# A change to a kernel

A Trainium2 kernel in raw Bass. Each change is traced through the code before it is run; then its result is given, and at the end why.

## The inputs

From the reference program:

~~~python
D_MODEL = 1024
BATCH = 1
SEQ = 256
DEPTH = 1
CHUNK = 64
Q_BLOCK = 128
HEAD_DIM = 64
H_DIFF = 4
H_FOX = 6
H_CHUNK = 6
N_PREV_CHUNKS = 8
REL_CLIP = 128
D_FF = 2816
CONV_WIDTH = 3
PLE_DIM = 256
EPS = 1e-6
NEG_INF = -1e30
W_DIFF = H_DIFF * HEAD_DIM
W_FOX = H_FOX * HEAD_DIM
W_CHUNK = H_CHUNK * HEAD_DIM
MIX_WIDTH = W_DIFF + W_FOX + W_CHUNK
IN_SIZES = (W_DIFF,) * 5 + (W_FOX,) * 3 + (H_FOX,) + (W_CHUNK,) * 3
IN_COLS = sum(IN_SIZES)
IN_SPLITS = tuple(int(c) for c in np.cumsum(IN_SIZES)[:-1])
ALIBI_SLOPES = tuple(2.0 ** (-8.0 * (h + 1) / H_DIFF) for h in range(H_DIFF))
DEPTH_2 = 2
MEM_LEN = 256
N_EVEN = (DEPTH_2 + 1) // 2
N_ODD = DEPTH_2 // 2
MLSTM_HEADS = 4
MLSTM_DQK = 64
MLSTM_DV = 128
MLSTM_CHUNK = 64
GATE_SOFTCAP = 15.0
SB_HEADS = 4
SB_DH = 128
SB_BLOCK = 128
GDN_HEADS = 8
GDN_DK = 128
GDN_DV = 128
GDN_CONV = 4
GDN_CHUNK = 64
XA_HEADS = 4
XA_DH = D_MODEL // XA_HEADS
D_FF_2 = 4 * D_MODEL
ML_QK = MLSTM_HEADS * MLSTM_DQK
AB_OUT = ML_V + SB_W
def setup_inputs(seed=0):
    out = dict(first_inputs(seed))
    for name, value in second_inputs(seed + 1).items():
        if name != "x":
            out[name + "_2"] = value
    return out
def setup_inputs(seed=0):
    import zlib
    import numpy as np
    out = dict(_drawn_inputs(seed))
    spreads = {}
    factors = {'rel_bias': 5.333,
     'conv_b': 3.318,
     'ln_ple': 5.499,
     'mix_norm_2': 3.103,
     'ab_b_i_2': 8.0,
     'ab_head_gain_2': 8.0,
     'c_head_gain_2': 8.0,
     'xa_norm_2': 8.0,
     'mem_norm_2': 8.0,
     'mlp_norm_2': 2.761,
     'final_norm_2': 2.856}
    for name, (base, spread) in spreads.items():
        noise = np.random.default_rng([zlib.crc32(name.encode()), seed]).standard_normal(out[name].shape)
        drawn = base * np.exp(spread * noise) if base else spread * noise
        out[name] = jnp.asarray(drawn.astype(out[name].dtype))
    for name, factor in factors.items():
        out[name] = (out[name] * factor).astype(out[name].dtype)
    return out
~~~

## The kernel

This version passes the check below. Parts that the changes do not touch are left out, as marked.

~~~python
from contextlib import ExitStack
import concourse.bass as bass
from concourse import mybir
P = 128
T = 256
TT = T // P
D = 1024
DC = D // P
EPS = 1e-6
BIG = 1e30
RING = 4
UNIT = 2048
PART = UNIT // 2
# ... lines 14 to 28 left out
def weight_plan():
# ... lines 30 to 36 left out
    def keys(l, *pieces):
        for i in pieces:
            c0, tiles = KEY_PIECES[l][i]
            plan.append((f"xk{l}_{i}", f"xa_wk{l}", "cols" if tiles == 2 else "half", c0 * P))
# ... lines 41 to 43 left out
    plan.append(("fg", "gates", "half", 0))
# ... lines 45 to 60 left out
    plan.append(("ab_g", "gates", "half", 128))
# ... lines 62 to 65 left out
    for l in range(2):
        if l:
            keys(1, 1)
            plan.append(("c_g", "gates", "half", 256))
# ... lines 70 to 82 left out
def build_two_blocks(nc, I, out):
# ... lines 84 to 86 left out
    for n, (stage, _w, kind, _at) in enumerate(plan):
        first_unit.setdefault(stage, n)
        first_part.append(len(unit_of))
        unit_of.extend([n] * (1 if kind == "half" else 2))
    first_part.append(len(unit_of))
    with ExitStack() as ctx:
# ... lines 93 to 96 left out
        X = sb("resid", [P, TT, D])
        HN = sb("normed", [P, TT, D])
# ... lines 99 to 113 left out
        ln_cols = sb("ln_cols", [P, 10, DC])
# ... lines 115 to 123 left out
        rstd = sb("rstd", [P, 2])
# ... lines 125 to 128 left out
        PS = ctx.enter_context(nc.psum_tensor("ps", [P, 8, 512], F32))
        G, A = 0, 4
        def view(first, shape, parts=P, of=None):
# ... lines 132 to 134 left out
            v = (arena if of is None else of)[0:parts, first:first + n]
# ... lines 136 to 162 left out
        s_hn_act = sem("normed_first_half")
        s_hn_dve = sem("normed_second_half")
        s_tp = sem("transposed")
        s_th = sem("turned_hi")
        s_tl = sem("turned_lo")
        s_acc = sem("rows_product_done")
        s_out = sem("out_stored")
        S = {}
# ... lines 171 to 188 left out
        def weights_sp(sp, start, end):
            for n, (stage, w, kind, at) in enumerate(plan[start:end], start):
# ... lines 191 to 193 left out
                W = I[w]
                if kind == "half":
                    dst = raw[:, slot, 0:PART].rearrange("p (c n) -> p c n", c=DC)
                    src = W[:, at:at + P].rearrange("(c p) n -> p c n", p=P)
                elif kind == "cols":
                    dst = raw[:, slot, :].rearrange("p (c n) -> p c n", c=DC)
                    src = W[:, at:at + 256].rearrange("(c p) n -> p c n", p=P)
                else:
                    k, per, c0, width = at
                    dst = raw[:, slot, 0:per * width].rearrange("p (c n) -> p c n", c=per)
                    src = W[k * P:(k + per) * P, c0:c0 + width].rearrange("(c p) n -> p c n", p=P)
                if n == 0:
                    sp.dma_start(dst[:, :, 0:P], src[:, :, 0:P]).then_inc(s_first_part, 16)
                    dst, src = dst[:, :, P:256], src[:, :, P:256]
                sp.dma_start(dst, src).then_inc(s_unit[slot], 16)
        def part_views(p):
# ... lines 210 to 214 left out
            if plan[n][2] == "half":
# ... lines 216 to 220 left out
        def split(eng, upto):
            who = "act" if eng is act else "dve"
            for p in range(split_n[who], min(upto + 1, len(unit_of))):
                r, h, l = part_views(p)
                n = unit_of[p]
                if eng is act:
# ... lines 227 to 232 left out
                    act.activation(h, r, ACT.Copy).then_inc(s_hi, 1)
                else:
                    dve.wait_ge(s_hi, p + 1)
                    dve.tensor_tensor(l, r, h.bitcast(F32), ALU.subtract).then_inc(s_lo, 1)
# ... lines 237 to 239 left out
        def split_through(eng, stage, more):
            split(eng, last_part(stage) + more)
        def cols_part(n, f, rhs, bank, ready=None):
# ... lines 243 to 253 left out
        def cols_unit(stage, u, rhs, bank, free=None, ready=None):
# ... lines 255 to 259 left out
        def cols_done(eng, stage, u, more=3):
            last = first_part[first_unit[stage] + u + 1] - 1
            if eng is act or eng is dve:
                split(eng, last + more)
            eng.wait_ge(s_used, last + 1)
# ... lines 265 to 272 left out
        def rows_done(eng, stage, b, more=2):
            banks, before = ROWS[stage]
            split_through(eng, stage, more)
            if b < banks - 1:
                eng.wait_ge(s_acc, before + b + 1)
            else:
                eng.wait_ge(s_used, last_part(stage) + 1)
        def rows_product(stage, lhs, chunks, width=D, base=G, ready=None, free=None, free_tile=None, banks=None,
# ... lines 281 to 283 left out
            if banks is None:
# ... lines 285 to 327 left out
        def half(h):
            return slice(512 * h, 512 * (h + 1))
# ... lines 330 to 333 left out
        def norm_stats_act(i, src, ready, scaled=None):
            for t in range(TT):
                for h in range(2):
                    ready(act, 2 * t + h)
                    act.activation(HN[:, t, half(h)], src[:, t, half(h)], ACT.Square,
# ... lines 339 to 345 left out
                act.activation(rstd[:, t:t + 1], lnv[:, t:t + 1], ACT.Exp, scale=-0.5).then_inc(s_rstd, 1)
            if scaled:
                scaled(1)
        def first_norm_act():
            act.wait_ge(s_x_in[0], 16)
            for h in range(2):
                act.activation(HN[:, 0, half(h)], X[:, 0, half(h)], ACT.Square,
                               accum_out=stat[:, h:h + 1]).then_inc(s_stat, 1)
            for t in range(TT):
                if t == 0:
                    act.wait_ge(s_stat, 2)
                act.wait_ge(s_mean0, t + 1)
                act_then(act.activation(lnv[:, t:t + 1], stat[:, 2 * t + 1:2 * t + 2], ACT.Ln,
# ... lines 359 to 365 stand in the diff
            dve.wait_ge(s_x_in[1], 16)
            for h in range(2):
                x = X[:, 1, half(h)]
                dve_then(dve.tensor_tensor_reduce(out=HN[:, 1, half(h)], in0=x, in1=x, scale=1.0, scalar=0.0,
                                                  op0=ALU.mult, op1=ALU.add, accum_out=stat[:, 2 + h:3 + h]))
                if h == 0:
                    first_half_dve(0, 0)
            dve.tensor_scalar(mean0[:, 1:2], stat[:, 2:3], 1.0 / D, EPS, ALU.mult, ALU.add).then_inc(s_mean0, 1)
# ... lines 374 to 380 stand in the diff
                ready(act, 2 * t + h)
                act.activation(HN[:, t, half(h)], X[:, t, half(h)], ACT.Square,
                               accum_out=stat[:, 2 * t + h:2 * t + h + 1]).then_inc(s_stat, 1)
            act.wait_ge(s_stat, 4 * i + 2 * t + 2)
            act.wait_ge(s_mean0, 2 * i + t + 1)
            act_then(act.activation(lnv[:, t:t + 1], stat[:, 2 * t + 1:2 * t + 2], ACT.Ln,
                                    bias=mean0[:, t:t + 1], scale=1.0 / D))
            act.activation(rstd[:, t:t + 1], lnv[:, t:t + 1], ACT.Exp, scale=power).then_inc(s_rstd, 1)
        def raw_turn_act(i, m, gain, ready, power, between=None, before=None):
# ... lines 390 to 392 left out
            turn_act(m, HT, gain, between)
            raw_stats_act(i, 1, ready, power)
        def raw_turn_dve(i, m, gain, between=None):
            turn_dve(m, HT, gain, between)
# ... lines 397 to 404 left out
        def turn_half_pe(m, h, ready):
            for t in range(TT):
                ready(t, h)
                for c in range(4 * h, 4 * h + 4):
                    mm = pe.transpose(PS[:, turn_bank(m) + c // 2, (c % 2) * T + t * P:(c % 2) * T + (t + 1) * P],
                                      X[:, t, c * P:(c + 1) * P], ident[:, :])
                    if t == TT - 1 and c % 2:
                        mm.then_inc(s_tp, 1)
        HN_BEFORE = {0: 0, 1: 2, 2: 4, 4: 6, 5: 8, 7: 10, 8: 12}
# ... lines 414 to 420 stand in the diff
            if ready:
                ready(dve, 1)
                first_half_dve(i, 0)
                ready(dve, 3)
            for t in range(TT):
# ... lines 426 to 432 stand in the diff
        TURN_BANK = {3: G, 5: G, 7: G, 11: G}
        def turn_bank(m):
            return TURN_BANK.get(m, A)
        def turn_pe(m, src, ready, free=None):
            if free:
                free()
            for t in range(TT):
                for c in range(DC):
                    if c % 4 == 0:
                        ready(t, c // 4)
                    mm = pe.transpose(PS[:, turn_bank(m) + c // 2, (c % 2) * T + t * P:(c % 2) * T + (t + 1) * P],
                                      src[:, t, c * P:(c + 1) * P], ident[:, :])
                    if t == TT - 1 and c % 2:
                        mm.then_inc(s_tp, 1)
# ... lines 447 to 487 stand in the diff
            def ready(eng, b):
                if b == 0:
                    split_through(eng, SUMMED[r - 1], 2)
                eng.wait_ge(s_x, sum_at(r, b // 2, b % 2))
            return ready
        WB = (0, 1, 3, 2)
        SUM_BANKS = {"w_out": WB, "down": range(A, A + 4), "ab_out": (2, 3, 0, 1),
                     "c_out": (0, 1, 4, 5)}
        def resid_add_dve(stage, i, scaled_by=None, ahead_of_last=None):
            first = stage in ("xo0", "xo1")
            for n in range(4):
# ... lines 499 to 502 left out
                x = X[:, b // 2, half(b % 2)]
                if scaled_by is None:
                    dve.tensor_tensor(x, PS[:, SUM_BANKS.get(stage, range(4))[b], :], x, ALU.add).then_inc(s_x, 1)
                else:
                    dve.wait_ge(s_rstd, 2 * scaled_by + 2)
                    dve.scalar_tensor_tensor(out=x, in0=PS[:, G + b, :], scalar=rstd[:, b // 2:b // 2 + 1], in1=x,
# ... lines 509 to 525 left out
        MIX = HN[:, :, :].rearrange("p t d -> p (t d)")
# ... lines 527 to 530 left out
        def early_sp(sp):
            for t in range(TT):
                sp.dma_start(X[:, t, :], I["x"][t * P:(t + 1) * P, :]).then_inc(s_x_in[t], 16)
            for dst, src in ((ln_cols[:, :, :], I["ln_cols"].rearrange("p (a b) -> p a b", a=10)),
                             (qk_cols[:, :], I["qk_cols"])):
                sp.dma_start(dst, src).then_inc(s_early, 16)
# ... lines 537 to 540 left out
        def small_sp(sp):
            for dst, src in ((gate_p[:, :], I["gate_p"]),
# ... lines 543 to 546 left out
                sp.dma_start(dst, src).then_inc(s_small, 16)
# ... lines 548 to 612 left out
        def lam_dve():
            dve.wait_ge(named("lam_exp"), 1)
            dve_then(dve.tensor_tensor(lam[:, 4:5], lam[:, 3:4], lam[:, 2:3], ALU.subtract))
# ... lines 616 to 651 left out
        def mix_pe():
# ... lines 653 to 668 left out
                    for i, (x, w) in enumerate(((HT[0], wh), (HT[0], wl), (HT[1], wh))):
                        mm = pe.matmul(PS[:, q % 3, t * T:(t + 1) * T], x[:, k, t * P:(t + 1) * P], w[:, c:c + 256],
                                       start=(k == 0 and i == 0), stop=(k == DC - 1 and i == 2))
                    if t and k % 4 == 3:
                        mm.then_inc(s_used, 1)
            def squares(u, s):
                pe.wait_ge(named("qk_sq"), u + 1)
                if u >= 1:
# ... lines 677 to 683 stand in the diff
                    pe.wait_ge(named("sub_rs"), 1)
                pe.matmul(PS[:, SQB, :], halves[:, :], SQ[:, u % 2, :], start=True, stop=True).then_inc(named("qk_ss"), 1)
            def scores(b):
                qt, kt, _bias, kind, _c, m = PAIRS[b]
# ... lines 688 to 694 stand in the diff
                    if b - 2 in WEIGHED:
                        pe.wait_ge(named("at_pt"), weighed_before(b - 2) + 1)
                    else:
                        pe.wait_ge(named("at_low"), b - 1)
                s0 = pair_banks(b)
                for t, c0, nk in ((0, 0, P), (1, P, T)):
                    for h in range(2):
# ... lines 702 to 710 left out
            def turn(b):
# ... lines 712 to 735 left out
            def after(s):
# ... lines 737 to 750 left out
                if s in TURN_AT:
                    turn(TURN_AT[s])
            for s, (q, f) in enumerate(SLOTS):
# ... lines 754 to 760 left out
                if s == 7:
                    turn_pe(1, HN, norm_ready_pe(1))
# ... lines 763 to 778 left out
        def mix_act():
# ... lines 780 to 789 left out
            def value(q, j):
                act.wait_ge(s_used, first_part[q + 1])
                act.activation(V1[:, :, 256 * j:256 * (j + 1)], PS[:, q % 3, :].rearrange("p (t n) -> p t n", t=TT),
                               ACT.Copy).then_inc(named("v_a"), 1)
# ... lines 794 to 807 left out
            def turned_p(b):
# ... lines 809 to 814 left out
                act.activation(PT[:, b % 2, :, :], PS[:, s0:s0 + 2, 0:384], ACT.Copy).then_inc(named("at_pt"), 1)
            def out_high(b):
                n = weighed_before(b)
                act.wait_ge(named("at_pv"), n + 1)
                act.activation(om_t(0, PAIRS[b][4]), PS[:, pv_bank(b), 0:T], ACT.Copy).then_inc(named("om_th"), 1)
# ... lines 820 to 828 left out
            def sub_high():
                act.wait_ge(named("sub_t"), 1)
                act.activation(OMT[0], TD.rearrange("p (c n) -> p c n", c=2), ACT.Copy).then_inc(named("sub_th"), 1)
# ... lines 832 to 859 left out
        def mix_dve():
# ... lines 861 to 867 left out
            def fg_signs(s, q):
# ... lines 869 to 872 left out
                dve.scalar_tensor_tensor(out=FG[:, 2, :], in0=FG[:, 1, :], scalar=2.0, in1=FG[:, 0, :],
                                         op0=ALU.mult, op1=ALU.subtract).then_inc(named("fg_z"), 1)
# ... lines 875 to 881 left out
            def fg_sums():
                dve.wait_ge(named("fg_ln"), 1)
                dve_then(dve.tensor_tensor(FG[:, 0, :], FG[:, 1, :], FG[:, 2, :], ALU.subtract))
# ... lines 885 to 932 left out
            def out_low(b):
# ... lines 934 to 938 left out
                else:
                    dve.wait_ge(named("om_th"), weighed_before(b) - 1)
                    dve.tensor_tensor(om_t(1, c), o, om_t(0, c).bitcast(F32),
                                      ALU.subtract).then_inc(named("at_o"), 1)
# ... lines 943 to 946 left out
            def sub_low():
                dve.wait_ge(named("sub_th"), 1)
                dve.tensor_tensor(OMT[1], TD.rearrange("p (c n) -> p c n", c=2), OMT[0].bitcast(F32),
                                  ALU.subtract).then_inc(named("sub_tl"), 1)
# ... lines 951 to 1002 left out
        def up_act():
# ... lines 1004 to 1008 left out
            def high(j):
                act.wait_ge(named("up_g"), j + 1)
                act.activation(GT[0][:, 2 * j:2 * j + 2, :], GF[:, j % 2, :, :], ACT.Copy).then_inc(named("up_gh"), 1)
# ... lines 1012 to 1027 left out
        def up_dve():
            def low(j):
                dve.wait_ge(named("up_gh"), j + 1)
                dve.tensor_tensor(GT[1][:, 2 * j:2 * j + 2, :], GF[:, j % 2, :, :],
                                  GT[0][:, 2 * j:2 * j + 2, :].bitcast(F32), ALU.subtract).then_inc(named("up_gl"), 1)
# ... lines 1033 to 1077 left out
        def ple_p_act():
            act.wait_ge(named("p_turned"), 1)
            act.activation(PTT[0], PS[:, A + 3, :].rearrange("p (c n) -> p c n", c=2), ACT.Copy).then_inc(named("p_t"), 1)
        def ple_p_dve():
            dve.wait_ge(named("p_t"), 1)
            dve.tensor_tensor(PTT[1], PS[:, A + 3, :].rearrange("p (c n) -> p c n", c=2), PTT[0].bitcast(F32),
                              ALU.subtract).then_inc(named("p_l"), 1)
# ... lines 1085 to 1092 left out
        def ple_proj_act():
            for b in range(4):
                rows_done(act, "ple_proj", b)
                act.activation(PP[:, b // 2, half(b % 2)], PS[:, G + b, :], ACT.Copy).then_inc(named("ple_pp"), 1)
        def ple_act():
            for b in range(4):
                rows_done(act, "ple_gate", b)
                act.wait_ge(s_rstd, 2 * 3 + 2)
                act.activation(SG[:, b // 2, half(b % 2)], PS[:, G + b, :], ACT.Sigmoid,
                               scale=rstd[:, b // 2:b // 2 + 1]).then_inc(named("ple_sg"), 1)
        def ple_dve():
            for b in range(4):
                rows_done(dve, "ple_gate", b)
                dve.wait_ge(named("ple_sg"), b + 1)
                dve_then(dve.tensor_tensor(PG[:, b % 2, :], PP[:, b // 2, half(b % 2)], SG[:, b // 2, half(b % 2)],
                                           ALU.mult))
                x = X[:, b // 2, half(b % 2)]
# ... lines 1110 to 1140 left out
        def ab_pe():
# ... lines 1142 to 1187 left out
            def weigh(n):
# ... lines 1189 to 1199 left out
                else:
                    if n == 4:
                        pe.wait_ge(named("ab_svr"), 2)
                    v = slice((n - 4) * P, (n - 3) * P)
# ... lines 1204 to 1206 left out
            def turn(c):
# ... lines 1208 to 1217 left out
            def after(s):
# ... lines 1219 to 1224 left out
                if s in AB_TURN_AT:
                    turn(AB_TURN_AT[s])
# ... lines 1227 to 1251 left out
        def ab_act():
            cols_done(act, "ab_mqk", 0)
            act.activation(ABT[:, 8:10, :], PS[:, A, :].rearrange("p (c n) -> p c n", c=2),
                           ACT.Copy).then_inc(named("ab_ca"), 1)
# ... lines 1256 to 1283 left out
            def high(c):
                act.wait_ge(named("ab_tp"), c // 2 + 1)
                act.activation(ab_group(0, c), PS[:, 7, :].rearrange("p (c n) -> p c n", c=2),
                               ACT.Copy).then_inc(named("ab_th"), 1)
            def out_high(n):
                act.wait_ge(named("ab_pv"), n + 1)
                act.activation(ab_t(0, n), PS[:, 6, 0:T], ACT.Copy).then_inc(named("ab_oh"), 1)
            base = first_part[first_unit["ab_sqk"]]
            for s in range(NSL + DC - 1):
                split(act, base + s + 3)
                if s < 8 and s % 2:
                    u, tile = s // 2, SQK_TILE[s // 2]
                    act.wait_ge(s_used, base + s + 1)
                    act.activation(ABT[:, tile:tile + 2, :], PS[:, u, :].rearrange("p (c n) -> p c n", c=2), ACT.Copy,
                                   scale=(1.0 if tile >= 4 else P ** -0.5)).then_inc(named("ab_ca"), 1)
                if s == NSL - 1:
                    for t in range(TT):
                        rows_done(act, "ab_sv", t)
                        act.activation(SV[:, t, :], PS[:, G + t, :], ACT.Copy).then_inc(named("ab_svr"), 1)
# ... lines 1303 to 1315 left out
        def ab_dve():
# ... lines 1317 to 1324 left out
            dve.scalar_tensor_tensor(out=R(3), in0=R(2), scalar=2.0, in1=R(6), op0=ALU.mult,
                                     op1=ALU.subtract).then_inc(named("ab_row"), 1)
# ... lines 1327 to 1330 left out
            dve_then(dve.tensor_tensor(R(6), R(2), R(5), ALU.subtract))
            dve_then(dve.tensor_tensor_scan(R(7), R(6), R(6), 0.0, ALU.add, ALU.bypass))
            dve_then(dve.scalar_tensor_tensor(out=R(10), in0=R(1), scalar=15.0, in1=R(7), op0=ALU.mult,
                                              op1=ALU.subtract))
# ... lines 1335 to 1406 left out
            def head_gates(g):
# ... lines 1408 to 1411 left out
                for n in (2 * g, 2 * g + 1):
                    for t in range(TT):
                        cols = slice(n * P, (n + 1) * P)
# ... lines 1415 to 1418 left out
            def low(c):
                dve.wait_ge(named("ab_th"), c // 2 + 1)
                dve.tensor_tensor(ab_group(1, c), PS[:, 7, :].rearrange("p (c n) -> p c n", c=2),
                                  ab_group(0, c).bitcast(F32), ALU.subtract).then_inc(named("ab_tl"), 1)
            def out_low(n):
                dve.wait_ge(named("ab_oh"), n - 3)
                dve.tensor_tensor(ab_t(1, n), PS[:, 6, 0:T], ab_t(0, n).bitcast(F32),
                                  ALU.subtract).then_inc(named("ab_o"), 1)
# ... lines 1427 to 1445 left out
        def gate_gain_pool(gate, gain, heads, sem_name, per_tile, told):
            for t in range(TT):
                pool.wait_ge(named(sem_name), per_tile * (t + 1))
                g = gate[:, t, :].rearrange("p (h d) -> p h d", h=heads)
                pool.tensor_tensor(g, g, gain, ALU.mult).then_inc(named(told), 1)
        XQ = view(16 * 256, (8, T))
        XK = view(76 * 256, (8, T))
        XV = view(32 * 256, (TT, D))
# ... lines 1454 to 1457 left out
        def key_pe(l, i, bank, free=None):
# ... lines 1459 to 1478 left out
        def key_evac(l, i, eng, bank):
            cols_done(eng, f"xk{l}_{i}", 0, 0)
            c0, tiles = KEY_PIECES[l][i]
            src = PS[:, bank, 0:tiles * T].rearrange("p (c n) -> p c n", c=tiles)
            if eng is dve:
                dve.tensor_copy(XK[:, c0:c0 + tiles, :], src).then_inc(named("xk_d"), 1)
            else:
                act.activation(XK[:, c0:c0 + tiles, :], src, ACT.Copy).then_inc(named("xk_a"), 1)
        def splits_between(eng, stage, at):
            return lambda c2: split_through(eng, stage, at[c2])
        XV_BASE = (A, G)
        def xa_v_pe(l):
            def ready(k):
                if l == 0 and k == 5:
# ... lines 1493 to 1499 stand in the diff
            for b in (k, k + 2):
                rows_done(eng, f"xv{l}", b)
                dst = XV[:, b // 2, (b % 2) * 512:(b % 2 + 1) * 512]
                if k:
                    dve.tensor_copy(dst, PS[:, XV_BASE[l] + b, :]).then_inc(named("xv_d"), 1)
                else:
                    act.activation(dst, PS[:, XV_BASE[l] + b, :], ACT.Copy).then_inc(named("xv_a"), 1)
            split_through(eng, f"xv{l}", 4)
        def xa_pe(l, turn, turn_next):
# ... lines 1509 to 1518 left out
            def unit(u):
                free(u)
                for f in range(2):
# ... lines 1522 to 1524 left out
                    bank = XQ_BANKS[u % 2] + f
                    for k in range(DC):
                        if u == 0 and f == 0:
                            turned(turn, pe)(k)
                        pe.matmul(PS[:, bank, :], wh[:, k, :], HT_BOTH[:, :, k, :], start=(k == 0), stop=False)
                        mm = pe.matmul(PS[:, bank, 0:T], wl[:, k, :], HT[0][:, k, :], start=False, stop=(k == DC - 1))
                    mm.then_inc(s_used, 1)
# ... lines 1532 to 1538 stand in the diff
                    pe.wait_ge(named(("xv_a", "xv_d")[h]), 2)
                if h >= 2:
                    pe.wait_ge(named("xa_pt"), h0 + h - 1)
                for t in range(TT):
                    for c in range(2):
                        mm = pe.matmul(PS[:, A + 2 + h % 2, t * T:(t + 1) * T], XQ[:, 2 * h + c, t * P:(t + 1) * P],
                                       key_at(l, 2 * h + c), start=(c == 0), stop=(c == 1))
                mm.then_inc(named("xa_s"), 1)
# ... lines 1547 to 1594 left out
        def xa_act(l):
            h0 = 4 * l
            def query(u):
                cols_done(act, f"xq{l}", u)
                act.activation(XQ[:, 2 * u:2 * u + 2, :], xq_banks(u, 1), ACT.Copy,
# ... lines 1600 to 1609 left out
            def turned_p(h):
# ... lines 1611 to 1613 left out
                act.activation(XPT[:, h % 2, :, :].rearrange("p m (t n) -> p t m n", t=2),
                               PS[:, A + 2 + h % 2, :].rearrange("p (t m n) -> p t m n", t=2, m=2),
                               ACT.Copy).then_inc(named("xa_pt"), 1)
            def out_high(h):
                act.wait_ge(named("xa_pv"), h0 + h + 1)
                act.activation(XO[0][:, 2 * h:2 * h + 2, :],
                               PS[:, XO_BANK[h], :].rearrange("p (c n) -> p c n", c=2),
                               ACT.Copy).then_inc(named("xa_oh"), 1)
# ... lines 1622 to 1640 left out
        def xa_dve(l):
# ... lines 1642 to 1648 left out
            def least(h):
                dve.wait_ge(named("xa_s"), h0 + h + 1)
                dve.tensor_reduce(XMN[:, 0, 2 * h:2 * h + 2],
                                  PS[:, A + 2 + h % 2, :].rearrange("p (t n) -> p t n", t=2), AX.X,
# ... lines 1653 to 1659 left out
            def out_low(h):
                dve.wait_ge(named("xa_oh"), h0 + h + 1)
                dve.tensor_tensor(XO[1][:, 2 * h:2 * h + 2, :],
                                  PS[:, XO_BANK[h], :].rearrange("p (c n) -> p c n", c=2),
                                  XO[0][:, 2 * h:2 * h + 2, :].bitcast(F32), ALU.subtract).then_inc(named("xa_o"), 1)
# ... lines 1665 to 1684 left out
        RLU = HN[:, 0, :].rearrange("p (a c n) -> p a c n", a=2, c=2)
        RSQ = HN[:, 1, :].rearrange("p (a c n) -> p a c n", a=2, c=2)
        NM1 = D_FF_2 // 256
        def mlp_pe(l, turn):
            def half_unit(u, f, ks):
# ... lines 1690 to 1693 left out
                for k in ks:
                    if u == 0 and f == 0:
                        turned(turn, pe)(k)
# ... lines 1697 to 1703 left out
            turn_half_pe(turn, 1, resid_ready)
# ... lines 1705 to 1716 left out
        def mlp_act(l):
# ... lines 1718 to 1722 left out
            for u in range(NM1):
# ... lines 1724 to 1726 left out
                act.activation(HB[:, u % 2, :, :], m1_banks(u, 1), ACT.Copy).then_inc(named("m1_b"), 1)
# ... lines 1728 to 1737 left out
        def mlp_dve(l):
            def low(u):
                dve.wait_ge(named("m1_h"), NM1 * l + u + 1)
                dve.wait_ge(named("m1_f"), NM1 * l + u + 1)
                dve.tensor_tensor(HID[1][:, 2 * u:2 * u + 2, :], RSQ[:, u % 2, :, :],
                                  HID[0][:, 2 * u:2 * u + 2, :].bitcast(F32), ALU.subtract
# ... lines 1744 to 1775 left out
        TE = HN[:, 0, :].rearrange("p (a h n) -> p a h n", a=2, h=4)
        TQ = HN[:, 1, :].rearrange("p (h n) -> p h n", h=8)
        ORS = HN[:, :, :].rearrange("p t (a n) -> p (t a) n", a=2)
        GAB = row[0:72, ROW_LAM:ROW_LAM + T]
        GR = [HN[0:40, 0, T * j:T * (j + 1)] for j in range(4)]
        GS = [HN[0:8, 1, T * j:T * (j + 1)] for j in range(4)]
# ... lines 1782 to 1823 left out
        def tok(c):
            return slice(c * P, (c + 1) * P)
        def c_pe():
# ... lines 1827 to 1913 left out
            def blocks(bank, lhs, rhs, told, rows=(0, 1)):
                for s in range(2):
                    for m in range(8):
                        for hg in range(2):
# ... lines 1918 to 1920 left out
                            r = slice(64 * b, 64 * b + 64)
# ... lines 1922 to 2034 left out
        def c_act():
# ... lines 2036 to 2050 left out
            act_then(act.activation(SELR[:, :], ident[0:8, 0:8], ACT.Copy))
            for u in range(NCU):
                if u == 10:
                    cols_done(act, "c_gate0", 0)
                    act.activation(SGT[:, 0:2, :], PS[:, A, :].rearrange("p (c n) -> p c n", c=2),
                                   ACT.Copy).then_inc(named("c_ge"), 1)
                cols_done(act, *unit_at(u))
                for f in range(2):
                    t = TILE[u] + f
                    ins = act.activation(CC[:, u % 4, f, :], PS[:, G + u % 4, f * T:(f + 1) * T], ACT.Copy,
# ... lines 2061 to 2075 left out
            def gate_evac(u):
                act.wait_ge(s_used, GP0 + 2 * u + 2)
                act.activation(SGT[:, 2 * u:2 * u + 2, :], PS[:, u % 2, :].rearrange("p (c n) -> p c n", c=2),
                               ACT.Copy).then_inc(named("c_ge"), 1)
            def values(gi):
                hg, c = divmod(gi, 2)
                act.wait_ge(named("c_turn"), gi + 1)
                for j in range(4):
                    ins = act.activation(QKV[:, 16 + 4 * hg + j, tok(c)], PS[:, 1 - gi // 2, j * P:(j + 1) * P], ACT.Copy,
                                         scale=GE[:, c, 4 * hg + j:4 * hg + j + 1])
                ins.then_inc(named("c_scaled"), 1)
            def keys(gi):
                hg, c = divmod(gi, 2)
                act.wait_ge(named("c_turn"), gi + 5)
                for j in range(4):
                    h = 4 * hg + j
                    scale = GE[:, 1, 32 + h:33 + h] if c else GX[:, 1, h:h + 1]
                    ins = act.activation(QKV[:, 8 + h, tok(c)], PS[:, gi % 2, j * P:(j + 1) * P], ACT.Copy, scale=scale)
                ins.then_inc(named("c_scaled"), 1)
            def y_high(lvl):
                act.wait_ge(named("c_ym"), 2 * lvl + 1)
                act.activation(YI[:, 0, :, :], PS[:, 2, :].rearrange("p (m n) -> p m n", m=8),
                               ACT.Copy).then_inc(named("c_ya"), 1)
# ... lines 2099 to 2126 left out
            act.activation(YI[64:128, 0, :, :], PS[64:128, 2, :].rearrange("p (m n) -> p m n", m=8),
                           ACT.Copy).then_inc(named("c_ya"), 1)
# ... lines 2129 to 2131 left out
            act.activation(XF[0:64, 0, :, 64:128], PS[0:64, 4, :].rearrange("p (m n) -> p m n", m=8), ACT.Copy,
                           scale=-1.0).then_inc(named("c_ya"), 1)
            for hg in range(2):
                act.wait_ge(named("c_chunk_pe"), 3 + hg)
                act.activation(NW[:, hg, :, :], PS[:, 4 + hg, :].rearrange("p (h n) -> p h n", h=4), ACT.Copy,
                               scale=-1.0).then_inc(named("c_chunk_act"), 1)
            for hg in range(2):
                act.wait_ge(named("c_chunk_pe"), 5 + hg)
                act.activation(S1[:, hg, :, :], PS[:, 6 + hg, :].rearrange("p (h n) -> p h n", h=4),
                               ACT.Copy).then_inc(named("c_chunk_act"), 1)
# ... lines 2142 to 2153 left out
            def out_high(b):
                act.wait_ge(named("c_gated"), 2 * b + 2)
                act.activation(HT[0][:, 2 * b:2 * b + 2, :], OTM[:, b, :].rearrange("p (c n) -> p c n", c=2),
                               ACT.Copy).then_inc(named("c_oh"), 1)
# ... lines 2158 to 2169 left out
        def c_pool():
# ... lines 2171 to 2178 left out
            def masked(lvl, hg):
                for b in range(2):
                    r = slice(64 * b, 64 * b + 64)
# ... lines 2182 to 2190 left out
            for hg in range(2):
                pool_then(pool.tensor_tensor(XT[:, hg, :, :], idb, LT[:, 0, hg, :, :], ALU.subtract))
# ... lines 2193 to 2212 left out
        def c_dve():
# ... lines 2214 to 2229 left out
            dve.scalar_tensor_tensor(out=GR[2], in0=GR[1], scalar=2.0, in1=GR[0], op0=ALU.mult,
                                     op1=ALU.subtract).then_inc(named("c_row"), 1)
            dve.memset(GAB[:, :], 0.0)
            def gate_rows():
                dve.wait_ge(named("c_log"), 1)
                dve_then(dve.tensor_tensor(GR[0], GR[0], GR[3], ALU.add))
                dve_then(dve.tensor_tensor(GR[0], GR[0], GR[1], ALU.subtract))
# ... lines 2237 to 2250 left out
                dve.tensor_tensor(RBK[:, 1, :], CRK, RBK[:, 0, :].bitcast(F32), ALU.subtract)
# ... lines 2252 to 2256 left out
                dve_then(dve.tensor_tensor(RBQ[:, 1, :], CRQ, RBQ[:, 0, :].bitcast(F32), ALU.subtract))
# ... lines 2258 to 2264 left out
            dve_then(dve.tensor_tensor(GX[:, 0, :], PS[:, A + 3, 144:152], GCB[:, 0, 0:8], ALU.subtract))
            dve.sem_inc(named("c_row"), 1)
            conv(NCU - 1)
            def exponents(n):
                hg, j0 = heads_at(n)
                dve.wait_ge(named("c_p"), 2 * n + 1)
                for i in range(4):
                    h, c = 4 * hg + j0 + i // 2, i % 2
                    ins = dve.scalar_tensor_tensor(out=TE[:, n % 2, i, :], in0=PS[:, MB[n], i * P:(i + 1) * P],
                                                   scalar=GCB[:, c, h:h + 1], in1=neg_ge[:, 0, :],
                                                   op0=ALU.subtract, op1=ALU.add)
# ... lines 2276 to 2284 left out
            def eight(bank, r=slice(0, P)):
# ... lines 2286 to 2294 left out
            def masked(lvl):
                for b in range(2):
                    r = slice(64 * b, 64 * b + 64)
# ... lines 2298 to 2311 left out
            low, high = slice(0, 64), slice(64, P)
            for lvl in range(1, LEVELS):
# ... lines 2314 to 2319 left out
                r = slice(0, P) if lvl < 5 else low
                for hg in range(2):
                    dve.wait_ge(named("c_pm"), 2 * (lvl - 1) + hg + 1)
                    dve_then(dve.tensor_tensor(XI[r, hg, :, :], XI[r, hg, :, :], eight(4 + hg, r), ALU.subtract))
                    dve.sem_inc(named("c_x"), 1)
                for hg in range(2):
# ... lines 2326 to 2328 left out
                    if lvl < 5:
                        dve_then(dve.tensor_tensor(XT[:, hg, :, :], XT[:, hg, :, :], eight(6 + hg), ALU.subtract))
                        dve.sem_inc(named("c_xt"), 1)
                    else:
                        dve.wait_ge(s_used, GP0 + 8)
                        dve.tensor_tensor(XF[high, hg, :, 64:128], XT[high, hg, :, :], eight(6 + hg, high), ALU.subtract)
                        dve.tensor_tensor(XF[low, hg, :, 0:64], XT[low, hg, :, :], eight(6 + hg, low),
                                          ALU.subtract).then_inc(named("c_xt"), 1)
# ... lines 2337 to 2357 left out
            def out_low(b):
                dve.wait_ge(named("c_oh"), b + 1)
                dve.tensor_tensor(HT[1][:, 2 * b:2 * b + 2, :], OTM[:, b, :].rearrange("p (c n) -> p c n", c=2),
                                  HT[0][:, 2 * b:2 * b + 2, :].bitcast(F32), ALU.subtract).then_inc(named("c_ol"), 1)
# ... lines 2362 to 2375 left out
        def final_pool():
            for n in range(3):
                t, h = divmod(n, 2)
                pool.wait_ge(s_x, sum_at(9, t, h))
                pool.tensor_tensor(XG[:, t, half(h)], X[:, t, half(h)], final_gain(h),
                                   ALU.mult).then_inc(named("final_gain"), 1)
        def final_act():
            def square(n):
                t, h = divmod(n, 2)
                resid(9)(act, n)
                act.activation(HN[:, t, half(h)], X[:, t, half(h)], ACT.Square,
                               accum_out=stat[:, n:n + 1]).then_inc(s_stat, 1)
            def root(t):
# ... lines 2389 to 2392 left out
                act.activation(rstd[:, t:t + 1], lnv[:, t:t + 1], ACT.Exp, scale=-0.5).then_inc(s_rstd, 1)
                act.wait_ge(s_rstd, 2 * 10 + t + 1)
            def scale(t, h):
                act.activation(HN[:, t, half(h)], XG[:, t, half(h)], ACT.Copy,
                               scale=rstd[:, t:t + 1]).then_inc(named(f"final_act_{t}"), 1)
# ... lines 2398 to 2407 left out
        def final_dve():
            def scale(t, h):
                dve.wait_ge(s_rstd, 2 * 10 + t + 1)
                dve.tensor_scalar(HN[:, t, half(h)], XG[:, t, half(h)], rstd[:, t:t + 1], None,
# ... lines 2412 to 2415 left out
            dve_then(dve.tensor_tensor(XG[:, 1, half(1)], X[:, 1, half(1)], final_gain(1), ALU.mult))
# ... lines 2417 to 2419 left out
        def final_sp(sp):
            for told, n, t, h in (("final_act_0", 1, 0, 1), ("final_dve", 1, 0, 0), ("final_dve", 2, 1, 1),
                                  ("final_act_1", 1, 1, 0)):
                sp.wait_ge(named(told), n)
                sp.dma_start(out[t * P:(t + 1) * P, half(h)], HN[:, t, half(h)]).then_inc(s_out, 16)
# ... lines 2425 to 2450 left out
        def _(p_):
            pe.wait_ge(s_const, 1)
            turn_pe(0, HN, norm_ready_pe(0))
            mix_pe()
            key_pe(0, 0, A)
            turn_pe(3, HN, norm_ready_pe(2))
# ... lines 2457 to 2460 left out
            turn_pe(4, X, raw_ready_pe(2), lambda: pe.wait_ge(s_x, 4 * 2))
# ... lines 2462 to 2465 left out
            turn_pe(5, HN, norm_ready_pe(4))
            key_pe(0, 5, A + 2)
            ab_pe()
            for l in range(2):
                if l:
                    key_steps(range(0, 4))
                    turn_pe(9, HN, norm_ready_pe(7))
# ... lines 2473 to 2475 left out
                    turn_pe(11, HN, norm_ready_pe(8))
# ... lines 2477 to 2481 left out
        def _(p_):
# ... lines 2483 to 2487 left out
            turn_act(0, HT, LN_MIX, lambda c2: split(act, 1) if c2 == 1 else None)
            mix_act()
            norm_act(2, X, resid(1))
# ... lines 2491 to 2500 left out
            norm_act(4, X, resid(3))
# ... lines 2502 to 2505 left out
            for l in range(2):
                if l:
                    norm_act(7, X, resid(6))
# ... lines 2509 to 2511 left out
                    act.activation(KEY_TILE[:, :], PS[:, G, 0:T], ACT.Copy).then_inc(named("xk_e"), 1)
                    c_act()
                norm_act(5 + 3 * l, X, resid(4 + 3 * l))
# ... lines 2515 to 2532 left out
        def _(p_):
# ... lines 2534 to 2537 left out
            turn_dve(0, HT, LN_MIX, lambda c2: split(dve, 1) if c2 == 1 else None)
# ... lines 2539 to 2541 left out
            norm_dve(2, X)
# ... lines 2543 to 2548 left out
            def between_gate(c2):
                split_through(dve, "ple_proj", (2, 3, 3, 4)[c2])
                if c2 == 2:
# ... lines 2552 to 2556 left out
            norm_dve(4, X)
# ... lines 2558 to 2561 left out
            for l in range(2):
                if l:
                    norm_dve(7, X)
# ... lines 2565 to 2568 left out
                norm_dve(5 + 3 * l, X)
# ... lines 2570 to 2587 left out
def laid_out(v):
# ... lines 2589 to 2609 left out
    a["ln_cols"] = lns.reshape(10, 8, 128).transpose(2, 0, 1).reshape(128, 80)
# ... lines 2611 to 2614 left out
    cc = np.concatenate([f["conv_w"][0], f["conv_b"]], axis=0)
    a["conv_cols"] = cc.reshape(4, 44, 128).transpose(2, 1, 0).reshape(128, 176)
# ... lines 2617 to 2631 left out
    I = {n: nc.dram_tensor(f"in_{n}", a.shape, _mybir.dt.from_np(a.dtype), kind="ExternalInput").ap()
         for n, a in arrays.items()}
# ... lines 2634 to 2637 left out
~~~

## The check

Each version is built for the chip and then run in the instruction-level simulator with its race detector on. The run must end, and the outputs must be finite and agree with the reference within bounds. A version can fail by a data race, a semaphore race, a deadlock, NaN or inf, wrong values, a read of memory that it has not written, or a refusal by the build. The simulator fills memory that was never written with NaN and refuses most reads of bytes that still belong to an earlier tile. The race detector takes semaphore waits and drains, with what follows from them, as order. Queue order serves between TensorE's matmuls and transposes, except in the row-tile case below; on another engine it does not order a compute instruction's write after an earlier compute instruction's read, whatever the distance. It also counts as data races, when nothing orders them, two engines on one PSUM bank and 32-partition quadrant, reads included; two matmuls from different row tiles of one tiling mode into one bank and quadrant; and two Pool instructions in which different Q7 cores both read or both write the same 16 partitions, the cores being counted from each operand's start partition. A wait on an engine's compute instruction covers its earlier compute instructions. Most reads of SBUF or PSUM bytes last written under another tensor's name are refused, padding included.

## Change 1, to the kernel above

~~~diff
--- before.py
+++ after.py
@@ -359,7 +359,7 @@
                                         bias=mean0[:, t:t + 1], scale=1.0 / D))
                 act.activation(rstd[:, t:t + 1], lnv[:, t:t + 1], ACT.Exp, scale=-0.5).then_inc(s_rstd, 1)
                 act.wait_ge(s_rstd, t + 1)
-                act.activation(HN[:, t, half(0)], X[:, t, half(0)], ACT.Copy,
+                act.activation(HN[:, t, half(1)], X[:, t, half(1)], ACT.Copy,
                                scale=rstd[:, t:t + 1]).then_inc(s_hn_act, 1)
             act.sem_inc(s_stat, 2)
         def first_norm_dve():
@@ -374,7 +374,7 @@
             dve.wait_ge(s_x_in[0], 16)
             for t in range(TT):
                 dve.wait_ge(s_rstd, t + 1)
-                dve.tensor_scalar(HN[:, t, half(1)], X[:, t, half(1)], rstd[:, t:t + 1], None,
+                dve.tensor_scalar(HN[:, t, half(0)], X[:, t, half(0)], rstd[:, t:t + 1], None,
                                   ALU.mult).then_inc(s_hn_dve, 1)
         def raw_stats_act(i, t, ready, power):
             for h in range(2):
@@ -414,7 +414,7 @@
         def norm_act(i, src, ready):
             def scaled(t):
                 act.wait_ge(s_rstd, 2 * i + t + 1)
-                act.activation(HN[:, t, half(0)], src[:, t, half(0)], ACT.Copy,
+                act.activation(HN[:, t, half(1)], src[:, t, half(1)], ACT.Copy,
                                scale=rstd[:, t:t + 1]).then_inc(s_hn_act, 1)
             norm_stats_act(i, src, ready, scaled)
         def norm_dve(i, src, ready=None):
@@ -426,7 +426,7 @@
                 if t:
                     first_half_dve(i, 1)
                 dve.wait_ge(s_rstd, 2 * i + t + 1)
-                dve.tensor_scalar(HN[:, t, half(1)], src[:, t, half(1)], rstd[:, t:t + 1], None,
+                dve.tensor_scalar(HN[:, t, half(0)], src[:, t, half(0)], rstd[:, t:t + 1], None,
                                   ALU.mult).then_inc(s_hn_dve, 1)
         def nth(m):
             return m - (m > 2) - (m > 6) - (m > 10)
@@ -447,41 +447,30 @@
         def turn_act(m, dst, gain=None, between=None):
             for c2 in range(4):
                 act.wait_ge(s_tp, 4 * nth(m) + c2 + 1)
-                if gain is None:
-                    act.activation(dst[0][:, 2 * c2:2 * c2 + 2, :],
-                                   PS[:, turn_bank(m) + c2, :].rearrange("p (c n) -> p c n", c=2), ACT.Copy).then_inc(s_th, 1)
-                else:
-                    for c in (0, 1):
-                        ins = act.activation(dst[0][:, 2 * c2 + c, :], PS[:, turn_bank(m) + c2, c * T:(c + 1) * T], ACT.Copy,
-                                             scale=ln_cols[:, gain, 2 * c2 + c:2 * c2 + c + 1])
-                    ins.then_inc(s_th, 1)
+                for c in (0, 1):
+                    ins = act.activation(dst[0][:, 2 * c2 + c, :], PS[:, turn_bank(m) + c2, c * T:(c + 1) * T], ACT.Copy,
+                                         scale=ln_cols[:, gain, 2 * c2 + c:2 * c2 + c + 1])
+                ins.then_inc(s_th, 1)
                 if between:
                     between(c2)
         def turn_dve(m, dst, gain=None, between=None, pairs=range(4)):
             for c2 in pairs:
                 dve.wait_ge(s_th, 4 * nth(m) + c2 + 1)
-                if gain is None:
-                    cc = slice(2 * c2, 2 * c2 + 2)
-                    dve.tensor_tensor(dst[1][:, cc, :], PS[:, turn_bank(m) + c2, :].rearrange("p (c n) -> p c n", c=2),
-                                      dst[0][:, cc, :].bitcast(F32), ALU.subtract).then_inc(s_tl, 1)
-                else:
-                    for c in (0, 1):
-                        k = 2 * c2 + c
-                        ins = dve.scalar_tensor_tensor(
-                            out=dst[1][:, k, :], in0=PS[:, turn_bank(m) + c2, c * T:(c + 1) * T],
-                            scalar=ln_cols[:, gain, k:k + 1], in1=dst[0][:, k, :].bitcast(F32), op0=ALU.mult,
-                            op1=ALU.subtract)
-                    ins.then_inc(s_tl, 1)
+                for c in (0, 1):
+                    k = 2 * c2 + c
+                    dve.scalar_tensor_tensor(
+                        out=dst[1][:, k, :], in0=PS[:, turn_bank(m) + c2, c * T:(c + 1) * T],
+                        scalar=ln_cols[:, gain, k:k + 1], in1=dst[0][:, k, :].bitcast(F32), op0=ALU.mult,
+                        op1=ALU.subtract).then_inc(s_tl, 1)
                 if between:
                     between(c2)
         def turned(m, eng):
             def ready(k):
-                if k % 2 == 0:
-                    eng.wait_ge(s_tl, 4 * nth(m) + k // 2 + 1)
+                eng.wait_ge(s_tl, DC * nth(m) + k + 1)
             return ready
         def norm_ready_pe(i):
             def ready(t, h):
-                pe.wait_ge((s_hn_act, s_hn_dve)[h], HN_BEFORE[i] + t + 1)
+                pe.wait_ge((s_hn_dve, s_hn_act)[h], HN_BEFORE[i] + t + 1)
             return ready
         SUMMED = ["w_out", "down", "ple_gate", "ab_out", "xo0", "m20", "c_out", "xo1", "m21"]
         def resid(r):
@@ -677,7 +666,7 @@
                     pe.wait_ge(named("qk_rs"), u)
                 else:
                     pe.wait_ge(s_const, 2)
-                    pe.wait_ge(s_tl, 4)
+                    pe.wait_ge(s_tl, DC)
                 if weighed:
                     pe.wait_ge(named("at_o"), weighed)
                 if s > SUB_SUM_AT:
@@ -688,7 +677,7 @@
                 if b in QK_NEED:
                     pe.wait_ge(named("qk_done"), QK_NEED[b])
                 if b == 0:
-                    pe.wait_ge(s_tl, 4 * 2)
+                    pe.wait_ge(s_tl, DC * 2)
                 elif b == 4:
                     pe.wait_ge(named("fg_ready"), 1)
                 if b >= 2:
@@ -1493,7 +1482,7 @@
                     turn_pe(7, HN, norm_ready_pe(5))
             def free():
                 if l:
-                    pe.wait_ge(s_tl, 4 * nth(11) + 4)
+                    pe.wait_ge(s_tl, DC * nth(11) + DC)
             rows_product(f"xv{l}", chunk(MEMT), DC, base=XV_BASE[l], ready=ready, free=free)
         def xa_v_evac(l, eng):
             k = 0 if eng is act else 1
@@ -1532,7 +1521,7 @@
             def scores(h):
                 pe.wait_ge(named("xq"), 4 * l + h + 1)
                 if h == 0:
-                    pe.wait_ge(s_tl, 4 * nth(turn) + 4)
+                    pe.wait_ge(s_tl, DC * nth(turn) + DC)
                     pe.wait_ge(named("xk_a"), 3 + 3 * l)
                     pe.wait_ge(named("xk_d"), 3 + l)
                 if l == 0 and h < 2:
~~~

### Trace

Step 1. Hunks in order.
- `first_norm_act`: the ACT copy into HN moves from half(0) to half(1); `s_hn_act` increment unchanged.
- `first_norm_dve`: the DVE scaling moves from half(1) to half(0); `s_hn_dve` unchanged.
- `norm_act` / `norm_dve`: same exchange, for every later norm that goes through them.
- `turn_act`: the `gain is None` branch goes; `s_th` still rises once per pair.
- `turn_dve`: the `None` branch goes; `s_tl` rises once per chunk, 8 per turn instead of 4.
- `turned`: waits at every k for `DC * nth(m) + k + 1`.
- `norm_ready_pe`: h=0 maps to `s_hn_dve`, h=1 to `s_hn_act`.
- `squares`, `scores(0)`, `xa_v_pe.free`, `xa_pe.scores`: 4, 8, 4*nth+4 become 8, 16, 8*nth+8.

Step 2. First norm, HN[:, 0]. ACT squares both halves, increments `s_stat`, waits `act.wait_ge(s_stat, 2)`, then Ln and Exp with `s_rstd`. Does the new DVE write to HN[:, 0, half(0)] meet the ACT square of the same bytes? DVE has `dve.wait_ge(s_rstd, t + 1)`, an increment later than both squares on ACT, and that covers them. ACT's write to HN[:, 0, half(1)] follows its own `act.wait_ge(s_rstd, 1)`, so the square there is finished too. The reads of X[:, 0, half(0)] on DVE stand behind `dve.wait_ge(s_x_in[0], 16)`.

Step 3. First norm, HN[:, 1]. Here DVE writes the squares with `tensor_tensor_reduce` under `dve_then`, and afterwards increments `s_mean0`. ACT now overwrites half(1), the later of the two reductions. The mean instruction with `.then_inc(s_mean0, 1)` is issued after the h=1 reduction, and ACT executes `act.wait_ge(s_mean0, 2)` before its Ln for t=1. That wait covers the earlier DVE instruction. ACT's read of X[:, 1, half(1)] gets the DMA order through the same chain, from `dve.wait_ge(s_x_in[1], 16)`. DVE's half(0) write at t=1 waits for `s_rstd` 2, downstream of that chain.

Step 4. Later norms. `norm_stats_act` calls `ready(act, 2 * t + h)` for both halves before producing `s_rstd`. DVE's read of src half(0) comes after `dve.wait_ge(s_rstd, 2 * i + t + 1)`, so the residual sums of both halves are complete. For i=2, t=0 the wait is 5; for t=1 it is 6. ACT waits for the same values in `scaled`. Each half is written by exactly one engine, so HN is fully covered and no half keeps squares.

Step 5. PE readiness. `turn_pe` calls `ready(t, c // 4)` at c=0 and c=4. Chunks 0 to 3 are half(0), now DVE: `(s_hn_dve, s_hn_act)[0]`. Chunks 4 to 7 are half(1), now ACT. For i=0 the values are 1 and 2; for i=4 they are 7 and 8; for i=8 they are 13 and 14. Each engine still adds two per norm, in agreement with HN_BEFORE {0:0, 1:2, 2:4, 4:6, 5:8, 7:10, 8:12}. An exchange made on only one side would have failed here; both sides moved.

Step 6. Does `gain=None` still reach `turn_act` or `turn_dve`? The visible call passes `LN_MIX`, and the raw wrappers forward a gain. The turns are 0, 1, 3, 4, 5, 7, 8, 9, 11 and apparently 12, ten of them, and `ln_cols` has ten rows. That agrees with a gain for each turn. Most calls are left out.

Step 7. `s_tl` arithmetic. Turn 0 gives 1..8, turn 1 gives 9..16, turn 3 (nth 2) gives 17..24, turn 7 (nth 5) 41..48, turn 11 (nth 8) 65..72. `turned(0)` waits 1, 2, ..., 8; for turn 11 it waits 65 at k=0, 68 at k=3, 72 at k=7. Each chunk k is written in order on DVE, and each scalar_tensor_tensor increments for itself. The printed constants: `squares` needs turn 0, value 8; `scores(0)` needs turn 1, 16; `free` needs 8*8+8=72; xa for turn 7 needs 48. All equal the end of a turn. The increments come from DVE alone, so no foreign increment can satisfy one. With `pairs` split over calls the order remains ascending.

Step 8. Does the hi tile for odd k exist when PE reads it? DVE chunk k stands behind `dve.wait_ge(s_th, 4 * nth(m) + c2 + 1)`, and `s_th` is on ACT's second activation of the pair, covering the first. PE gets this through `s_tl`.

Step 9. PSUM banks. The finer signal releases PE after chunk 0 while DVE still reads chunk 1 from bank turn_bank+0. The Trainium skill's PSUM page makes any TensorE write beside a VectorE read in one bank and quadrant a collision, different columns included. So would the first product go into turn_bank+0? Under the old pair signal, k=0 started with that bank already released, so only a product in exactly that bank is newly exposed.
- Turn 0 is in A, banks 4 to 7; `mix_pe` writes `q % 3`, banks 0 to 2. Disjoint.
- Turn 4 is in A; `ple_gate` is read from `G + b`. Disjoint.
- Turn 5 is in G; the first unit `ab_mqk` is read from bank A. Disjoint.
- Turn 9 is in A; the c units are read from `G + u % 4`. Disjoint.
- Turn 11 is in G; `xv1` writes G, but `free` waits for 72, all of turn 11.
- Turn 7 is in G; the query uses `XQ_BANKS[u % 2] + f`, whose values are left out. Turns 3, 8 and 12 feed products whose banks are left out.
Once the first product reaches k=7, the turn is fully read.

Step 10. The legality of the operands: `scalar_tensor_tensor` has one PSUM input, one SBUF input and a per-partition SBUF scalar, the form that stood in the gain branch. The printed copies read and write SBUF with the same shapes as before. ACT's s_tp wait and the bank it reads are unaltered.

Step 11. HN reuse. ACT's squares of the next norm overwrite HN half(0), last written by DVE. Between them stands the PE transpose, which waited on `s_hn_dve`, and ACT's `s_tp` waits in `turn_act`. The chain stays whole with the halves exchanged.

Step 12. Weighing. Writers, counts and waits move together in all printed places. The riskiest new access is PE's first matmul after chunk 0 while DVE reads the other half of the turned bank; in the printed cases distinct banks (A against G) close it, or the full wait of 72. For turn 7 the bank is unseen, which leaves a possible data race as the main residual risk, along with an unseen stale `s_tl` wait. The forecast is a pass.

Verdict before the run: it passes the check (chance of passing: 76 in 100).

### Result

The version passed the check.

## Why change 1 passed

A near version failed with a data race:

~~~text
PsumBankConflict: PSUM bank conflict (core 0): DVE READ(ps) and the earlier Activation READ(ps) both use PSUM bank 4, partitions 0-31, and nothing orders them: the earlier instruction is Activation instruction #11 and engine DVE is only synchronized with Activation instructions through #10.
Prior Instruction I-9467 : ACT Activation out=[dt.float32r@split_arena_set+256:[[21504, 128], [1, 256]]] in=[dt.float32@ps_set+2304:[[4096, 128], [1, 256]], 0, dt.float32@ln_cols_set+1:[[80, 128], [1, 1]], 0] func=ActivationFunctionType.Copy  update:S[turned_hi]++1
[cut]
~~~

From that version to this one:

~~~diff
--- before.py
+++ after.py
@@ -449,13 +449,14 @@
                 act.wait_ge(s_tp, 4 * nth(m) + c2 + 1)
                 for c in (0, 1):
-                    act.activation(dst[0][:, 2 * c2 + c, :], PS[:, turn_bank(m) + c2, c * T:(c + 1) * T], ACT.Copy,
-                                   scale=ln_cols[:, gain, 2 * c2 + c:2 * c2 + c + 1]).then_inc(s_th, 1)
+                    ins = act.activation(dst[0][:, 2 * c2 + c, :], PS[:, turn_bank(m) + c2, c * T:(c + 1) * T], ACT.Copy,
+                                         scale=ln_cols[:, gain, 2 * c2 + c:2 * c2 + c + 1])
+                ins.then_inc(s_th, 1)
                 if between:
                     between(c2)
         def turn_dve(m, dst, gain=None, between=None, pairs=range(4)):
             for c2 in pairs:
+                dve.wait_ge(s_th, 4 * nth(m) + c2 + 1)
                 for c in (0, 1):
                     k = 2 * c2 + c
-                    dve.wait_ge(s_th, DC * nth(m) + k + 1)
                     dve.scalar_tensor_tensor(
                         out=dst[1][:, k, :], in0=PS[:, turn_bank(m) + c2, c * T:(c + 1) * T],
~~~

The riskiest place is `turn_act` beside `turn_dve`: both halves of a transposed pair lie in one bank, `PS[:, turn_bank(m) + c2, c * T:(c + 1) * T]`, and both engines read it. The message's rule, and the Trainium skill's PSUM page, count two engines on one bank and quadrant as a conflict even when both only read.

The near version incremented `s_th` after each chunk and let DVE wait for `DC * nth(m) + k + 1`. After chunk 0 DVE was free to read bank 4 while ACT still read chunk 1 there. The message fits: I-9467 reads `ps_set+2304`, which is 4 * 512 + 256, bank 4, second half, with `ln_cols_set+1`, chunk 1. DVE was synchronized only through Activation instruction #10, one short of #11. The DVE instruction is not printed; it is likely the chunk 0 `scalar_tensor_tensor` of the first turn.

Here `ins.then_inc(s_th, 1)` stands after both activations and `dve.wait_ge(s_th, 4 * nth(m) + c2 + 1)` before both DVE reads, so ACT has left the bank. Raising `s_tl` per chunk does not touch this handover. It only lets PE start on chunk 0 while DVE reads chunk 1, which is safe where the product lies in another bank. The exchange of HN halves is safe because `norm_ready_pe` was exchanged too.

On a chip. No chip run of this version is shown, and a pass in the simulator leaves that open.

The trace in hindsight. The forecast was right, though its weighing named a lesser risk. Step 8 quoted the deciding wait and noted that the increment covers both activations, but used it only for data readiness; ACT and DVE reading one bank was never raised. Step 9 knew the bank rule and applied it to PE against DVE only.

Step 11 is false for norm 8: "Between them stands the PE transpose". After turn 9 the printed `exponents` writes `TE`, a view of `HN[:, 0, :]`, before `norm_act(5 + 3 * l, ...)` squares there, so another chain must order it, in lines left out.

The counts of steps 4, 5 and 7 recount correctly. Steps 6 and 9 rested partly on left-out calls and banks; the pass settles for the checker the doubts about turn 7's banks and a stale `s_tl` wait.

To carry over. When a change makes semaphore signals finer for tiles that share a PSUM bank, check for each pair of engines, two readers included, that the first has finished with the whole bank before the second starts.
